# A change to a kernel

A Trainium2 kernel in raw Bass for eight cores. Each change is traced through the code before it is run; then its result is given, and at the end why.

## The inputs

From the reference program:

~~~python
D_MODEL = 1024
BATCH = 1
SEQ = 512
DEPTH = 1
GDN_HEADS = 4
GDN_DK = 64
GDN_DV = 64
GDN_CONV = 4
GDN_CHUNK = 64
MOBA_HEADS = 4
MOBA_HD = 64
MOBA_BLOCK = 256
MOBA_TOPK = 3
MOBA_QCHUNK = 32
MLA_HEADS = 4
MLA_Q_LORA = 192
MLA_KV_LORA = 128
MLA_NOPE = 64
MLA_ROPE = 32
MLA_V = 64
MLA_QBLOCK = 128
ROPE_THETA = 10000.0
S5_GROUP = 16
S5_GROUPS = 16
S5_WIDTH = S5_GROUP * S5_GROUPS
S5_STATE = 64
D_FF = 2816
FFN_CONV = 3
EPS = 1e-6
GDN_W = GDN_HEADS * GDN_DV
MOBA_W = MOBA_HEADS * MOBA_HD
MLA_W = MLA_HEADS * MLA_V
D_MIX = GDN_W + MOBA_W + MLA_W + S5_WIDTH
SPLITS = (GDN_HEADS * GDN_DK, GDN_HEADS * GDN_DK, GDN_W, GDN_W, GDN_HEADS, GDN_HEADS,
          MOBA_W, MOBA_W, MOBA_W,
          MLA_Q_LORA, MLA_KV_LORA, MLA_ROPE,
          S5_WIDTH)
N_IN = sum(SPLITS)
kernel_name = 'hymba_style_hybrid_trunk'
~~~

The reference program's inputs, by name, type and shape, before any split over the cores:

~~~text
x: float32 [1, 512, 1024]
norm1_g: float32 [1, 1024]
w_in: float32 [1, 1024, 2408]
gdn_conv_w: float32 [1, 4, 768]
gdn_a_log: float32 [1, 4]
gdn_dt_bias: float32 [1, 4]
gdn_norm_g: float32 [1, 64]
mla_q_norm_g: float32 [1, 192]
mla_w_uq: float32 [1, 192, 384]
mla_kv_norm_g: float32 [1, 128]
mla_w_ukv: float32 [1, 128, 512]
s5_lam_re: float32 [1, 16, 64]
s5_lam_im: float32 [1, 16, 64]
s5_b_re: float32 [1, 16, 64, 16]
s5_b_im: float32 [1, 16, 64, 16]
s5_c_re: float32 [1, 16, 16, 64]
s5_c_im: float32 [1, 16, 16, 64]
s5_d: float32 [1, 16, 16]
s5_log_dt: float32 [1, 16]
s5_glu_w: float32 [1, 256, 256]
s5_glu_b: float32 [1, 256]
w_out: float32 [1, 1024, 1024]
norm2_g: float32 [1, 1024]
ffn_w_up: float32 [1, 1024, 5632]
ffn_conv_w: float32 [1, 3, 5632]
ffn_w_down: float32 [1, 2816, 1024]
final_norm_g: float32 [1024]
~~~

## The kernel

This version passes the check below. Parts that the changes do not touch are left out, as marked.

~~~python
import math
from contextlib import ExitStack
import numpy as np
import concourse.bass as bass
from concourse import mybir
F32 = mybir.dt.float32
BF16 = mybir.dt.bfloat16
ALU = mybir.AluOpType
ACT = mybir.ActivationFunctionType
AX = mybir.AxisListType
CORES = 8
RING = 3
STRIP = 64
P = 128
L = 512
OWN = L // CORES
HALO = 2
WIN = OWN + HALO
W0 = L - WIN
PAD = WIN
D = 1024
KD = D // P
H = 4
HD = 64
PAIRS = H // 2
CH = 64
NCH = L // CH
QC = 2
QT = QC * CH
CONV = 4
QW = QT + CONV
LEVELS = 6
QLORA, KVLORA, ROPE, MLA_QK = 192, 128, 32, 96
G, GW, NS = 16, 16, 64
ST = G * NS // P
PROBS = 3
BLK = 4
DFF = 2816
JF = DFF // P
UPG = JF // 2
EPS = 1e-6
BIG = 1e30
ROUND = 1.5 * 2.0 ** 23
TWO_PI = (6.28125, 1.9350051879882812e-3, 3.0199159819567529e-7)
A_Q, A_K, A_V, A_Z, A_A, A_B, M_Q, M_K, M_V, C_Q, C_KV, C_KR, S_U = (
    0, 256, 512, 768, 1024, 1028, 1032, 1288, 1544, 1800, 1992, 2120, 2152)
MIX_ORDER = [0, 1, 6, 7, 2, 3, 4, 5]
WEAVE = """
m1.0.1 bt gkk.1 lt0 m2.0.1 lt1 uA:4 gkq.1 uA m1.0.2 lt2 gv.1 lt3 krope.0 uB:2 m2.0.2 uB:2 m1.1.0 uB:2
m1.0.3 uB:2 m1.1.1 z.0 su m2.0.3 m2.1.1 z.1 cq m1.0.4 horner.0 mk0:1 m1.1.2 mk0:2 m2.0.4 mk0:1 m2.1.2 mk0:1
m1.0.5 mk0:1 m1.1.3 mk0:2 m2.0.5 css m2.1.3 bu.0 yt.0 kvss m1.1.4 bu.1 zm:1 guw.0 zm:1 m2.1.4 zm:1 gpt.0 zm m1.1.5 scan.0 rec.0.0 mk1:2
m2.1.5 scan.1 rec.0.1 mk1:1 yt.1 scan.2 mk1:1 rec.0.2 mk1:1 cqn.0 guw.1 rec.0.3 mk1:1 rec.0.4 mk1:2 rec.0.5 mlaq gpt.1 y.0 rec.0.6 gelu.0 mlak0 rec.1.0
mlak1 rec.1.1 kcopy.0 glu.0 glu.1 mlavA gws.0 rec.1.2 mlavB gfin.0 rec.1.3 gout.0 score.0 rec.1.4 gfac.0
score.1 rec.1.5 gouT.0 score.2 diag.0 rec.1.6 out.2 gws.1 out.3 gfin.1 gout.1 gfac.1
pt.0 diag.1 score.3 out.0 pt.1 pv.0 gouT.1 diag.2 score.4 out.1 pt.2 pv.1 diag.3 score.5
pt.3 pv.2 diag.4 score.6 out.4 pt.4 pv.3 diag.5 score.7 out.5
pt.5 pv.4 diag.6 pt.6 pv.5 diag.7 pt.7 pv.6 out.6 pv.7 out.7
"""
CONSTS = [("ident", P), ("zeros", HALO), ("istack", CH), ("blockones", P), ("dmask", CH), ("level", LEVELS * CH),
# ... lines 60 to 65 left out
CONST_COLS = _at
VECS = [("n1", KD), ("n2", KD), ("conv", CONV * 6), ("qn", 2), ("kvn", 1), ("glub", 2), ("sd", 2), ("gn", 1), ("lre", ST),
# ... lines 68 to 72 left out
VEC_COLS = _at
UNIT = 4 * D
IN_UNITS = 6
U_TOK, U_LATE = 2, 5
U_OUT0 = IN_UNITS
U_FFN0 = U_OUT0 + 2
DPU = 4
DOWNS = -(-JF // DPU)
FFN_ORDER = [("up", 0), ("up", 1)]
for _n in range(DOWNS):
    FFN_ORDER += [("up", _g) for _g in (2 * _n + 2, 2 * _n + 3) if _g < UPG] + [("down", _n)]
UNITS = U_FFN0 + len(FFN_ORDER)
WARM = 3
UPW = 96
WIDE, WIDE_GROUPS = 1, 8
WUQ, WUKV, WGLU = 2 * D, 3 * D, 3 * D + 512
def constants(core):
    c = np.zeros((P, CONST_COLS), np.float32)
    def put(name, a):
        c[:a.shape[0], CO[name]:CO[name] + a.shape[1]] = a
# ... lines 93 to 115 left out
    put("ropec", np.tile(np.concatenate([cos, cos]), (4, 1)))
    put("ropes", np.tile(np.concatenate([-sin, sin]), (4, 1)))
# ... lines 118 to 122 left out
def vectors(a):
    v = np.zeros((P, VEC_COLS), np.float32)
    def put(name, arr, row=0, col=0):
        v[row:row + arr.shape[0], VO[name] + col:VO[name] + col + arr.shape[1]] = arr
# ... lines 127 to 134 left out
    put("gn", np.tile(a["gdn_norm_g"][0][:, None], (2, 1)))
# ... lines 136 to 152 left out
    def cols(at, n, width=P):
        t = np.zeros((KD, P, width), np.float32)
        t[:, :, :n] = w_in[:, at:at + n].reshape(KD, P, n)
        return t.transpose(1, 0, 2).reshape(P, KD * width)
    misc = np.zeros((KD, P, P), np.float32)
    for at, col, n in ((0, C_KR, 32), (32, C_KR + 16, 16), (48, C_KR, 16), (64, A_A, 4), (96, A_B, 4)):
        misc[:, :, at:at + n] = w_in[:, col:col + n].reshape(KD, P, n)
    misc = misc.transpose(1, 0, 2).reshape(P, D)
# ... lines 161 to 174 left out
    glu = a["s5_glu_w"][0].reshape(2, P, 256).transpose(1, 0, 2).reshape(P, 512)
# ... lines 176 to 187 left out
_INS = ["x", "norm1_g", "w_in", "gdn_conv_w", "gdn_a_log", "gdn_dt_bias", "gdn_norm_g", "mla_q_norm_g",
# ... lines 189 to 191 left out
def hybrid_core(nc, a):
    ctx = ExitStack()
    with ctx:
        def sb(name, shape, dt=F32):
            return ctx.enter_context(nc.sbuf_tensor(name, shape, dt))
        def sem(name):
            return ctx.enter_context(nc.semaphore(name))
        def sems(name):
            return [sem(f"{name}{p}") for p in range(PAIRS)]
# ... lines 201 to 203 left out
        spare = sb("spare", [P, UNIT])
        hT = sb("hT", [P, KD, PAD + L])
        rstd = sb("rstd", [P, L])
# ... lines 207 to 211 left out
        misc = sb("misc", [P, L])
        rows = sb("rows", [P, L])
# ... lines 214 to 220 left out
        GDN = 4 * 2 * L + 3 * L + 2 * 2 * QT
        expg = [sb(f"expg{p}", [P, QT]) for p in range(PAIRS)]
        glast = [sb(f"glast{p}", [P, NCH]) for p in range(PAIRS)]
        onorm = [sb(f"onorm{p}", [P, 2, QC]) for p in range(PAIRS)]
# ... lines 225 to 237 left out
        BC = 2 * ST * 2 * GW
# ... lines 239 to 253 left out
        arena = sb("arena", [P, PAIRS * GDN + S5T + 4 * ST * WIN])
        gdn = [arena[:, GDN * p:GDN * p + GDN] for p in range(PAIRS)]
# ... lines 256 to 261 left out
        g_all = gkv[:].rearrange("p j t -> p (j t)")[:, 0:JF * OWN].rearrange("p (j t) -> p j t", j=JF)
        rstd_row = gate[:, 0, :]
        def frame(k, first=0, n=L):
            return hT[:, k, PAD + first:PAD + first + n]
        blocks_of, stack_of = [], []
        for p in range(PAIRS):
            at, b, s = 0, {}, {}
            for n in ("KN", "LT", "KW", "KD"):
                b[n] = gdn[p][:, at:at + 2 * L].rearrange("p (c a i) -> p c a i", c=NCH, a=2)
                at += 2 * L
            for n in ("QD", "ATT"):
                b[n] = gdn[p][:, at:at + 2 * QT].rearrange("p (c a i) -> p c a i", c=QC, a=2)
                at += 2 * QT
            BLOCKED = at
            for n in ("DT", "M1", "U"):
                s[n] = gdn[p][:, at:at + L].rearrange("p (c i) -> p c i", c=NCH)
                at += L
            b["Y"] = b["V"] = b["KN"]
            b["W"] = b["LT"]
            s["X"] = s["DT"]
# ... lines 282 to 292 left out
        tmp = s5buf[:, S5T:S5T + 4 * ST * WIN]
        prod = tmp.rearrange("p (m s t) -> p m s t", m=4, s=ST)
        zprod = tmp[:, 0:4 * L].rearrange("p (m s b c) -> p m s b c", m=4, s=ST // 2, b=BLK)
        rotated = s5buf[:, 0:2 * ST * WIN].rearrange("p (r n) -> p r n", r=2)
        apart = s5buf[:, 2 * ST * WIN:3 * ST * WIN].rearrange("p (f m t) -> p f m t", f=2, m=4)
        rot4 = rotated.rearrange("p r (s t) -> p r s t", s=ST)
        late = spare[:]
        k96 = late[0:MLA_QK, 0:H * L].rearrange("p (h t) -> p h t", h=H)
        mlav = late[:, H * L:H * L + D].rearrange("p (b n) -> p b n", b=BLK)
        prob = [late[0:WIN, H * L + D + L * b:H * L + D + L * b + L] for b in range(PROBS - 1)] + [rows[0:WIN, :]]
        ropet = utok[:].rearrange("p b n -> p (b n)").rearrange("p (m t) -> p m t", m=2)
        x2T = utok[:].rearrange("p b n -> p (b n)")[:, 0:KD * WIN].rearrange("p (k t) -> p k t", k=KD)
        junk = mov[:].rearrange("p b n -> p (b n)")
        x2_squares = junk[:, 0:KD * WIN].rearrange("p (k t) -> p k t", k=KD)
        gain = rstd
        swapped = mix[0:32].rearrange("p k t -> p (k t)")[:, 0:L]
        y_sb = gkv[:].rearrange("p j t -> p (j t)")[:, JF * OWN:JF * OWN + L]
        slots = [[ring[:, r, :]] for r in range(RING)] + [[hT[:].rearrange("p k t -> p (k t)")[:, 0:UNIT]], [rot[:], s5w[:, 0:2 * D]]]
        slots += [[arena[:, UNIT * n:UNIT * n + UNIT]] for n in range(4)] + [[spare[:]]]
        S_FRAME, S_S5, S_GDN, S_S5BUF, S_SPARE = RING, RING + 1, RING + 2, RING + 5, RING + 6
        FFN_SLOTS = [S_FRAME, S_S5, S_S5BUF, U_LATE % RING, S_GDN, S_GDN + 1, S_GDN + 2, U_OUT0 % RING, S_SPARE,
                     (U_OUT0 + 1) % RING]
        ps = ctx.enter_context(nc.psum_tensor("ps", [P, 8 * L], F32))
        def bank(b, n=L, at=0):
            return ps[:, b * L + at:b * L + at + n]
        both_parts = ps[:, 4 * L:8 * L].rearrange("p (h q c a i) -> p h q c a i", h=2, q=PAIRS, c=NCH // 2, a=2)
        beta_k = utok[:].rearrange("p b n -> p (b n)").rearrange("p (c a i) -> p c a i", c=NCH, a=2)
        YT = ps[0:CH, 2 * L:4 * L].rearrange("p (c n) -> p c n", c=NCH)
        WB = ps[:, 2 * L:4 * L]
# ... lines 322 to 330 left out
        cleared, identity_set, blocks_clear, pad_clear, masks16 = (sem(n) for n in (
            "constants_set", "identity_set", "blocks_cleared", "pad_cleared", "bf16_masks_ready"))
# ... lines 333 to 338 left out
        pre_ps, pre_act, pre_dve, late_ps, late_act, late_dve = (sems(n) for n in (
            "operands_in_psum", "operands_by_scalar", "operands_by_vector", "outputs_in_psum", "outputs_by_scalar",
            "outputs_by_vector"))
        K_NORMED, DECAY_ARG, BETA_K, LT_DONE, KW_KD_DONE, ATT_DONE, BETA_V = range(1, 8)
        K_SUMS, GAMMA, BETA, KK, KQ, V_TOKENS = range(1, 7)
        K_SQUARES, K_FACTOR, G_LAST, G_EXP, K_HALF, K_BLOCKS, DECAY = range(1, 8)
        U_W, W_T, TRANSITIONS, W_STATE, O_PS, O_T = range(1, 7)
        U_DONE, W_DONE, WT_DONE, PT_DONE, O_SQUARES, O_FACTOR = range(1, 7)
        V_NEW, O_SUMS, O_HALF, O_NORMED, MIXED = range(1, 6)
        GATE_LOGS, GAMMAS, LAST_LESS_GAMMA, BETA_DECAY = range(1, 5)
        qd_ready, vbd_ready, m1_ps, m1_ready, x_ready, yt_ps, invT_ready, m2_ps, kv_ps, state_ready = (sems(n) for n in (
            "qd_blocks", "v_blocks", "m1_ps", "m1_ready", "inverse", "inverse_transposed", "inverse_blocks", "m2_ps",
            "state_ps", "state_ready"))
# ... lines 352 to 359 left out
        (cq_fac, kv_fac, cq_ready, kv_ready, q_copied, krot, kcopy) = (
            sem(n) for n in ("cq_factor", "ckv_factor", "cq_normed", "ckv_normed", "mla_q_copied", "rope_key",
                             "rope_key_copied"))
        sc_ps, sc_max, p_exp, diag_ready, pT_ps, pT_ready, pv_done, attmix = (sem(n) for n in (
            "scores", "scores_max", "prob_exp", "norm_diagonal", "prob_transposed", "probT_ready", "pv_done",
            "attention_mixed"))
# ... lines 366 to 371 left out
        def C(name, w=None, lo=0, hi=P, off=0):
            return const[lo:hi, CO[name] + off:CO[name] + off + (w or dict(CONSTS)[name])]
        def V(name, col=0, n=1, lo=0, hi=P):
            return vec[lo:hi, VO[name] + col:VO[name] + col + n]
        ident, istack = C("ident"), C("istack")
        S = lambda k: s5p[:, k, :]
        def blocks(t, c):
            return t[:, c].rearrange("p a i -> p (a i)")
        def flat(t):
            return t.rearrange("p c i -> p (c i)")
        def half(t, e):
            return t[HD * e:HD * e + HD]
        def ps3(b, n=NCH, at=0):
            return bank(b, n * CH, at).rearrange("p (c i) -> p c i", c=n)
        PARTS = {n: 8 for n in ("misc", "k0", "v0", "k1", "v1", "ckv", "mk0", "mk1", "mvA", "mvB", "uA", "uB")}
        PARTS.update(q=2, su=2, zm=4, cq=2)
        SUB = {"misc": (0, 0), "k0": (0, 1), "v0": (0, 2), "k1": (0, 3), "v1": (1, 0), "q": (1, 1), "ckv": (1, 3),
               "mk0": (5, 0), "mk1": (5, 1), "su": (3, 0), "zm": (4, 0), "cq": (3, 2)}
        SILU = ["k0", "v0", "q", "k1", "v1"]
        SIDE = {"qss": 2, "tok": 3}
        def done(name):
            return (side_done[name], 1) if name in SIDE else (tile_done, TN[name] + 1)
        def used(name):
            return (side_used[name], 1) if name in SIDE else (tile_used[TN[name] % 2], TN[name] // 2 + 1)
        def tile_bank(name):
            return SIDE[name] if name in SIDE else TN[name] % 2
        slot_of = [u % RING if u < U_FFN0 else FFN_SLOTS[(u - U_FFN0) % len(FFN_SLOTS)] for u in range(UNITS)]
        turn = [slot_of[:u + 1].count(slot_of[u]) for u in range(UNITS)]
        def loaded(u):
            return slot_loaded[slot_of[u]], 16 * len(slots[slot_of[u]]) * turn[u]
        def slot(u):
            return slots[slot_of[u]][0]
        def weights_at(u, at, n):
            pieces = slots[slot_of[u]]
            piece, at = divmod(at, UNIT // len(pieces))
            return pieces[piece][:, at:at + n]
        def tile(name):
            return [("proj", (name, i)) for i in range(PARTS.get(name, 1))] + [("evac", name)]
# ... lines 410 to 424 left out
        ORDER = [("rms", 0)] + tile("misc")[:8] + [("s5coef", 0), ("rmssum", 0), ("evac", "misc"), ("norm", 0), ("rows", 0)]
        ORDER += tile("k0") + [("rows", 1)] + tile("v0") + [("rows", 2), ("s5tab", 0)] + tile("q")
        ORDER += [("rows", 3), ("silu", "k0"), ("silu", "v0"), ("silu", "q"), ("identity", 0)] + tile("k1") + tile("tok")
# ... lines 428 to 433 left out
        OUTS = [arg for step, arg in ORDER if step == "out"]
        TILES = [arg for step, arg in ORDER if step == "evac" and arg not in SIDE]
        TN = {n: i for i, n in enumerate(TILES)}
        UNIT_FREE = {0: [done("k1")], 1: [done("ckv")], 2: [done("uB")], 3: [done("cq")], 4: [done("zm")],
                     5: [done("mlavB"), (glu_ps, 2)]}
        for n in range(2):
            UNIT_FREE[U_OUT0 + n] = [(out_done, max(i + 1 + (i == KD - 1) for i, k in enumerate(OUTS) if k // 4 == n))]
        for i, (part, n) in enumerate(FFN_ORDER):
            UNIT_FREE[U_FFN0 + i] = [(up_done if part == "up" else down_done, n + 1)]
        def slot_free(u):
            if turn[u] > 1:
                return UNIT_FREE[max(v for v in range(u) if slot_of[v] == slot_of[u])]
            first = {S_FRAME: [done("mk1")], S_SPARE: [(pv_done, 2 * H)], S_S5: [(y_ps, 1)], S_S5BUF: [(y_ps, 1)]}
            first.update({S_GDN + n: [(late_dve[p], MIXED) for p in range(1 if n == 0 else PAIRS)] for n in range(3)})
            return first.get(slot_of[u], [])
        def head_of(u):
            return u // H, u % H
        SCALE = (HD ** -0.5, MLA_QK ** -0.5)
        wide_free = {}
        last = None
# ... lines 454 to 469 left out
        def _(sp):
            sp.dma_start(n1[:], a["vectors"][:, 0:KD]).then_inc(s_n1, 16)
            for k in range(KD):
                sp.dma_start(frame(k), a["frame"][k]).then_inc(s_x[k], 16)
                if k == 0:
                    sp.dma_start(slot(0)[:, 0:D], a["weights"][0][:, 0:D]).then_inc(first_loaded[0], 16)
            sp.dma_start(vec[:], a["vectors"]).then_inc(s_vec, 16)
            for m in range(1, 3):
                sp.dma_start(slot(0)[:, D * m:D * m + D], a["weights"][0][:, D * m:D * m + D]).then_inc(first_loaded[m], 16)
            sp.dma_start(const[:], a["constants"]).then_inc(s_const, 16)
            sp.dma_start(slot(0)[:, 3 * D:], a["weights"][0][:, 3 * D:]).then_inc(loaded(0)[0], 16)
            for u in range(1, UNITS):
                for s, n in slot_free(u):
                    sp.wait_ge(s, n)
                if u == U_FFN0 + 1:
                    sp.wait_ge(*used("mlaq"))
                    sp.dma_start(x2T.rearrange("p k t -> p (k t)"), a["window"]).then_inc(s_win, 16)
                pieces = slots[slot_of[u]]
                n = UNIT // len(pieces)
                for i, piece in enumerate(pieces):
                    m = n if u < UNITS - 1 else min(n, D * (JF - DPU * (DOWNS - 1)) - n * i)
                    if m > 0:
                        sp.dma_start(piece[:, 0:m], a["weights"][u][:, n * i:n * i + m]).then_inc(loaded(u)[0], 16)
                if u == U_FFN0 + len(FFN_SLOTS):
                    sp.wait_ge(kv_ready, 1)
                    for hf in range(2):
                        sp.dma_start(gain[OWN * hf:OWN * hf + OWN, :],
                                     a["gain"][:, L * hf:L * hf + L].broadcast_to([OWN, L])).then_inc(s_gain, 16)
            sp.wait_ge(y_ready, 1)
            for hf in range(2):
                sp.dma_start(a["out"][:, L * hf:L * hf + L], y_sb[OWN * hf:OWN * hf + OWN, :]).then_inc(s_store, 16)
            sp.wait_ge(s_store, 32)
        @block.tensor
        def _(pe):
            def mm(out, lhsT, rhs, start=True, stop=True):
                return pe.matmul(out, lhsT, rhs, start=start, stop=stop)
            def strips(out, lhsT, rhs, start=True, stop=True):
                for at in range(0, lhsT.shape[-1], STRIP):
                    ins = mm(out[at:at + STRIP], lhsT[:, at:at + STRIP], rhs, start, stop)
                return ins
            def weights_of(name):
                if name in ("misc", "k0", "v0"):
                    pe.wait_ge(first_loaded[SUB[name][1]], 16)
                elif name in SUB:
                    pe.wait_ge(*loaded(SUB[name][0]))
                elif name in ("mvA", "mvB", "uA", "uB"):
                    pe.wait_ge(*loaded(U_TOK))
# ... lines 517 to 591 left out
            def inverse_transposed(p, l, key):
                s = stack_of[p]
                pe.wait_ge(x_ready[p], l + 1)
                if wide_free[key]:
                    pe.wait_ge(*wide_free[key])
                for c in range(NCH):
                    ins = pe.transpose(YT[:, c, :], s["X"][:, c], ident)
                ins.then_inc(yt_ps[p], 1)
            def col(p, c, w=CH, at=0):
                return bank(4 + p, w, at + w * c)
# ... lines 602 to 644 left out
                        ins = strips(bank(6 + p, CH, CH * c), blocks(blocks_of[p]["KN"], NCH - QC + c),
                                     gq[:, p, CH * c:CH * c + CH])
# ... lines 647 to 661 left out
                        ins = strips(col(p, c), blocks(blocks_of[p]["LT"], c), istack if l == 0 else stack_of[p]["X"][:, c])
# ... lines 663 to 701 left out
                    ins = strips(out, blocks(b["KD"], c), s["U"][:, c], True, c == 0)
# ... lines 703 to 719 left out
                        strips(col(p, c), blocks(b["QD"], c), s["state"][:, NCH - QC + c], True, False)
                        ins = strips(col(p, c), blocks(b["ATT"], c), s["vnew"][:, c], False, True)
# ... lines 722 to 726 left out
                        ins = strips(col(p, c, at=P), blocks(blocks_of[p]["QD"], c), istack)
# ... lines 728 to 851 left out
            def halves(lhsT, rhs, start, stop):
                for hf in range(2):
                    ins = mm(bank(0)[OWN * hf:OWN * hf + OWN], lhsT, rhs[hf], start, stop)
                return ins
            def down_part(n, u):
                pe.wait_ge(*loaded(u))
                if n == 0:
                    for k in range(4):
                        for hf in range(2):
                            mm(bank(0, P, P * k)[OWN * hf:OWN * hf + OWN], x2T[:, 4 * hf + k, HALO:WIN], ident, k == 0, False)
                for j in range(DPU * n, min(DPU * n + DPU, JF)):
                    if j % 2 == 0:
                        pe.wait_ge(g_ready, j // 2 + 1)
                    ins = halves(g_all[:, j], [weights_at(u, D * (j % DPU) + L * hf, L) for hf in range(2)], False,
                                 j == JF - 1)
                ins.then_inc(down_done, 1)
# ... lines 868 to 874 left out
        def _(act):
            chain_n = [0]
            def link(ins):
                chain_n[0] += 1
                ins.then_inc(act_step, 1)
                act.wait_ge(act_step, chain_n[0])
            def use_ln_exp():
                act.preload_act_table_set("natural_log_exp_and_others")
            use_ln_exp()
            act.wait_ge(cleared, 5)
            def inverse_blocks(p):
                for e in range(2):
                    act.activation(half(blocks_of[p]["Y"], e)[:, :, e, :], YT[:, :, CH * e:CH * e + CH],
                                   ACT.Copy).then_inc(invT_ready[p], 1)
            conv_n, mask_done = 0, False
            for step, arg in ORDER:
# ... lines 891 to 915 left out
                elif step == "evac":
# ... lines 917 to 934 left out
                    elif name == "qss":
                        act.wait_ge(*done(name))
                        link(act.activation(gqs[:].rearrange("p a t -> p (a t)"), bank(b, PAIRS * QT), ACT.Ln,
                                            bias=fixed[:, 0:1]))
# ... lines 939 to 950 left out
                    elif name in ("uA", "uB"):
                        act.wait_ge(pre_ps[PAIRS - 1], KK)
                        m = 2 * (name == "uB")
                        act.activation(utok[:, m:m + 2].rearrange("p m n -> p (m n)"), bank(b), ACT.Copy).then_inc(free, 1)
                    elif name == "ckv":
                        act.activation(ckv[:], bank(b), ACT.Copy)
                        act.activation(kvs[:], bank(b), ACT.Square).then_inc(free, 1)
                    elif name in ("mk0", "mk1"):
                        act.activation(mok[:, int(name[2])], bank(b), ACT.Copy).then_inc(free, 1)
# ... lines 960 to 979 left out
                    elif name == "mlaq":
                        for h in range(H):
                            e = h % 2
                            act.activation(q96[0:HD, h], bank(b, WIN, WIN * (h // 2))[HD * e:HD * e + HD],
                                           ACT.Copy).then_inc(q_copied, 1)
                    elif name in ("mlak0", "mlak1"):
                        for e in range(2):
                            ins = act.activation(k96[0:HD, 2 * int(name[-1]) + e], bank(b)[HD * e:HD * e + HD], ACT.Copy)
                        ins.then_inc(free, 1)
                    elif name in ("mlavA", "mlavB"):
                        m = 2 * (name == "mlavB")
                        act.activation(mlav[:, m:m + 2].rearrange("p m n -> p (m n)"), bank(b), ACT.Copy).then_inc(free, 1)
                elif step == "silu":
                    name = arg
                    if name in ("k0", "k1"):
                        act.preload_act_table(ACT.Silu)
                    if name == "k0":
                        act.wait_ge(k0_conv, 1)
# ... lines 998 to 1001 left out
                    if name == "q":
                        act.wait_ge(silu_done, SILU.index("q") + 1)
                        act.activation(gqs[:].rearrange("p a t -> p (a t)"), t, ACT.Square).then_inc(qsq, 1)
                elif step == "rows" and arg == 0:
                    act.wait_ge(*used("misc"))
                    act.wait_ge(s_vec, 16)
                    act.activation(aneg[64:68], V("alog", lo=64, hi=68), ACT.Exp)
# ... lines 1009 to 1018 left out
                elif step == "rows" and arg == 2:
# ... lines 1020 to 1022 left out
                    act.wait_ge(row_dve, LAST_LESS_GAMMA)
                    act.activation(rB, rows[0:4, :], ACT.Exp).then_inc(row_act, 1)
                    act.activation(rows[96:100, :], rD, ACT.Exp).then_inc(row_act, 1)
                elif step == "gnorm":
                    p = arg
                    t = flat(stack_of[p]["U"])
                    use_ln_exp()
                    act.wait_ge(silu_done, SILU.index(f"k{p}") + 1)
                    act.activation(t, gk[p], ACT.Square).then_inc(pre_act[p], 1)
                    act.wait_ge(pre_ps[p], K_SUMS)
                    link(act.activation(t, bank(4 + p), ACT.Ln, bias=fixed[:, 0:1]))
                    act.activation(t, t, ACT.Exp, scale=-0.5).then_inc(pre_act[p], 1)
                elif step == "gates":
                    p = arg
                    b, s = blocks_of[p], stack_of[p]
                    act.wait_ge(pre_ps[p], GAMMA)
                    act.activation(glast[p][:], ps3(6 + p)[:, :, CH - 1], ACT.Exp).then_inc(pre_act[p], 1)
                    act.activation(expg[p][:], bank(6 + p, QT, L - QT), ACT.Exp).then_inc(pre_act[p], 1)
                    act.wait_ge(pre_dve[p], K_NORMED)
                    act.wait_ge(blocks_clear, 2)
                    kk = gk[p].rearrange("p (c i) -> p c i", c=NCH)
                    for e in range(2):
                        act.activation(half(b["KN"], e)[:, :, e, :], half(kk, e), ACT.Copy).then_inc(pre_act[p], 1)
                    act.wait_ge(pre_dve[p], DECAY_ARG)
                    act.activation(flat(s["DT"]), flat(s["DT"]), ACT.Exp).then_inc(pre_act[p], 1)
                elif step in ("m1", "yt"):
                    p, l = (arg, LEVELS) if step == "yt" else arg
                    if l:
                        act.wait_ge(yt_ps[p], l)
                        inverse_blocks(p)
                elif step == "guw":
                    p = arg
                    act.wait_ge(late_ps[p], U_W)
                    act.activation(flat(stack_of[p]["U"]), bank(4 + p), ACT.Copy).then_inc(late_act[p], 1)
                    act.activation(blocks_of[p]["W"].rearrange("p c a i -> p (c a i)"), WB, ACT.Copy,
                                   scale=-1.0).then_inc(late_act[p], 1)
                elif step == "gpt":
                    p = arg
                    act.wait_ge(late_ps[p], W_T)
                    act.activation(blocks_of[p]["WT"].rearrange("p c a i -> p (c a i)"), bank(4 + p, 2 * QT),
                                   ACT.Copy).then_inc(late_act[p], 1)
                    act.wait_ge(late_ps[p], TRANSITIONS)
                    n = NCH - 1
                    act.activation(blocks_of[p]["Y"][:, 0:n].rearrange("p c a i -> p (c a i)"), WB[:, 0:P * n],
                                   ACT.Copy).then_inc(late_act[p], 1)
                elif step == "gout":
                    p = arg
                    act.wait_ge(late_ps[p], O_PS)
                    act.activation(flat(stack_of[p]["M1"])[:, 0:QT], bank(4 + p, QT), ACT.Square).then_inc(late_act[p], 1)
                elif step == "gfac":
                    p = arg
                    act.wait_ge(late_dve[p], O_SUMS)
                    link(act.activation(onorm[p][:, 1], onorm[p][:, 0], ACT.Ln, scale=1.0 / HD, bias=fixed[:, 0:1]))
                    act.activation(onorm[p][:, 1], onorm[p][:, 1], ACT.Exp, scale=-0.5).then_inc(late_act[p], 1)
                elif step == "gelu":
                    act.preload_act_table(ACT.Gelu_apprx_tanh)
# ... lines 1079 to 1086 left out
                    use_ln_exp()
                elif step == "score":
                    u = arg
                    m, h = head_of(u)
                    if u == 0:
                        act.wait_ge(*done("cq"))
                    if u >= PROBS:
                        act.wait_ge(pT_ps, u - PROBS + 1)
                    act.wait_ge(sc_max, u + 1)
                    act.activation(prob[u % PROBS], bank(6 + u % 2)[0:WIN], ACT.Exp, bias=smx[:, 1, u:u + 1], scale=SCALE[m],
                                   accum_out=smx[:, 2, u:u + 1]).then_inc(p_exp, 1)
                elif step == "pt":
                    u = arg
                    if u >= 2:
                        act.wait_ge(pv_done, u - 1)
                    act.wait_ge(pT_ps, u + 1)
                    act.activation(probT[:, u % 2].rearrange("p k q -> p (k q)"), bank(0, BLK * WIN),
                                   ACT.Copy).then_inc(pT_ready, 1)
                elif step == "pv" and arg % 2:
                    pr = arg // 2
                    act.wait_ge(pv_done, arg + 1)
                    act.activation(mix[:, 2 + pr], bank(1, WIN), ACT.Copy).then_inc(attmix, 1)
            for p in range(PAIRS):
                act.wait_ge(late_dve[p], MIXED)
            act.wait_ge(x2_ready, 2)
            act.activation(x2_squares, x2T, ACT.Square).then_inc(x2_sq, 1)
            act.wait_ge(row_ps, 1)
            link(act.activation(rstd_row, bank(6, WIN), ACT.Ln, scale=1.0 / D, bias=fixed[:, 0:1]))
            act.activation(rstd_row, rstd_row, ACT.Exp, scale=-0.5).then_inc(row_ready, 1)
            act.preload_act_table(ACT.Silu)
            def tile_of(g, m):
                return m // 2 * JF + 2 * g + m % 2
# ... lines 1119 to 1128 left out
            act.wait_ge(down_done, DOWNS)
            act.activation(junk[:, 0:L], bank(0), ACT.Square, accum_out=stat[:, 2:3]).then_inc(x3_sq, 1)
            act.wait_ge(x3_sum, 1)
            link(act.activation(stat[:, 3:4], bank(1, 1), ACT.Ln, scale=1.0 / D, bias=fixed[:, 0:1]))
            act.activation(stat[:, 3:4], stat[:, 3:4], ACT.Exp, scale=-0.5).then_inc(x3_fac, 1)
        @block.vector
        def _(dve):
            chain_n = [0]
            def link(ins):
                chain_n[0] += 1
                ins.then_inc(dve_step, 1)
                dve.wait_ge(dve_step, chain_n[0])
            def taps(dst, b, at, col, name):
                for tap, back in ((2, 1), (1, 2), (0, 3)):
                    n = dst.shape[1]
                    skip = max(0, back - at)
                    src = k0_raw[:, 0:n - skip] if name == "k0" else bank(b, n - skip, at + skip - back)
                    ins = dve.scalar_tensor_tensor(dst[:, skip:], src,
                                                   V("conv", 6 * tap + col), dst[:, skip:], ALU.mult, ALU.add)
                    if back < 3:
                        link(ins)
                return ins
            def tokc(q, p, e=None):
                v = tok[:] if e is None else tok[64 * e:64 * e + 64]
                return v[:, :, q, p:p + 1].broadcast_to([P if e is None else 64, NCH, CH])
            conv_n = 0
            for step, arg in ORDER:
# ... lines 1156 to 1281 left out
                    dve.tensor_tensor(gk[p], gk[p], flat(s["U"]), ALU.mult).then_inc(pre_dve[p], 1)
# ... lines 1283 to 1302 left out
                        ins = dve.tensor_tensor(hc(half(b["LT"], e)[:, :, e, :]), half(both_parts, e)[:, :, p, :, 0],
                                                hc(half(s["DT"], e)), ALU.mult)
# ... lines 1305 to 1315 left out
                        ins = dve.tensor_tensor(half(b["ATT"], e)[:, :, e, :], half(ps3(6 + p, QC), e),
                                                half(s["DT"], e)[:, NCH - QC:], ALU.mult)
                    ins.then_inc(pre_dve[p], 1)
                elif step == "gv":
                    p = arg
                    dve.wait_ge(pre_ps[p], V_TOKENS)
                    dve.tensor_tensor(stack_of[p]["U"], ps3(4 + p), tokc(1, p), ALU.mult).then_inc(pre_dve[p], 1)
                elif step == "m1":
                    p, l = arg
                    s = stack_of[p]
                    dve.wait_ge(m1_ps[p], l + 1)
                    mask = C("level", CH, off=CH * l).unsqueeze(1).broadcast_to([P, NCH, CH])
                    dve.tensor_tensor(s["M1"], ps3(4 + p), mask, ALU.mult).then_inc(m1_ready[p], 1)
                    if l == 0:
                        dve.wait_ge(m1_ready[p], 1)
                        dve.tensor_tensor(s["X"], istack.unsqueeze(1).broadcast_to([P, NCH, CH]), s["M1"],
                                          ALU.subtract).then_inc(x_ready[p], 1)
# ... lines 1333 to 1336 left out
                    dve.tensor_tensor(s["X"], s["X"], ps3(4 + p), ALU.subtract).then_inc(x_ready[p], 1)
                elif step == "rec":
                    p, c = arg
                    s = stack_of[p]
                    dve.wait_ge(kv_ps[p], c + 1)
                    kv = bank(4 + p, CH, 2 * P + CH * (c % 2))
                    if c == 0:
# ... lines 1344 to 1348 left out
                elif step == "gws":
                    p = arg
                    s = stack_of[p]
                    dve.wait_ge(late_ps[p], W_STATE)
                    dve.wait_ge(late_act[p], U_DONE)
                    dve.tensor_tensor(s["vnew"], s["U"][:, NCH - QC:], ps3(4 + p, QC, 3 * P), ALU.subtract).then_inc(late_dve[p], 1)
                elif step == "gout":
                    p = arg
                    dve.wait_ge(late_act[p], O_SQUARES)
                    dve.reduce_sum(onorm[p][:, 0], stack_of[p]["M1"][:, 0:QC], axis=AX.X).then_inc(late_dve[p], 1)
                elif step == "gfac":
                    p = arg
                    dve.wait_ge(late_act[p], O_FACTOR)
                    for e in range(2):
                        dve.tensor_tensor(half(blocks_of[p]["QD"], e)[:, :, e, :], half(ps3(4 + p, QC), e),
                                          half(onorm[p], e)[:, 1, :].unsqueeze(2).broadcast_to([HD, QC, HD]),
                                          ALU.mult).then_inc(late_dve[p], 1)
                elif step == "gouT":
                    p = arg
                    dve.wait_ge(late_ps[p], O_T)
                    dve.wait_ge(z_ready, 1)
                    dve.scalar_tensor_tensor(mix[:, p], bank(4 + p, WIN, P + QT - WIN), V("gn"), gz[:, p], ALU.mult,
                                             ALU.mult).then_inc(late_dve[p], 1)
                elif step == "z":
                    dve.wait_ge(z_ps, arg + 1)
# ... lines 1374 to 1430 left out
                elif step == "diag":
                    u = arg
                    dve.wait_ge(p_exp, u + 1)
                    if u >= PROBS:
                        dve.wait_ge(pT_ps, u - PROBS + 1)
                    link(dve.reciprocal(smx[:, 3, u:u + 1], smx[:, 2, u:u + 1]))
                    dve.tensor_scalar(diag[:, u % PROBS], C("ident", WIN, hi=WIN), smx[:, 3, u:u + 1], None,
# ... lines 1438 to 1470 left out
        def _(pool):
            chain_n = [0]
            def link(ins):
                chain_n[0] += 1
                ins.then_inc(pool_step, 1)
                pool.wait_ge(pool_step, chain_n[0])
            def copy(out, src):
                return pool.tensor_scalar(out, src, 1.0, 0.0, ALU.mult, ALU.add)
            pool.memset(rows[:], 0.0).then_inc(cleared, 1)
            pool.memset(fixed[:, 0:1], EPS).then_inc(cleared, 1)
            pool.memset(fixed[:, 1:2], math.log(HD ** -0.5)).then_inc(cleared, 1)
            pool.memset(fixed[:, 2:3], 1.0).then_inc(cleared, 1)
            pool.memset(ones[:], 1.0).then_inc(cleared, 1)
            pool.memset(hT[:, :, 0:PAD], 0.0).then_inc(pad_clear, 1)
            for p in range(PAIRS):
                pool.memset(gdn[p][:, 0:BLOCKED], 0.0).then_inc(blocks_clear, 1)
            link(pool.memset(ct.rearrange("p r s g c -> p (r s g c)"), 0.0))
            pool.wait_ge(s_vec, 16)
            for r in range(2):
                for g in range(2):
                    c_nat = V("c", ST * GW * r, ST * GW, lo=NS * g, hi=NS * g + NS).rearrange("p (s c) -> p s c", s=ST)
                    copy(ct[NS * g:NS * g + NS, r, :, g, :], c_nat).then_inc(ct_ready, 1)
                    pool.wait_ge(ct_ready, 2 * r + g + 1)
            for step, arg in ORDER:
# ... lines 1495 to 1521 left out
                elif step == "gates":
                    p = arg
                    pool.wait_ge(pre_act[p], G_EXP)
                    pool.wait_ge(q_ready, 1)
                    pool.wait_ge(blocks_clear, 2)
                    q = gq[:, p].rearrange("p (c i) -> p c i", c=QC)
                    eg = expg[p][:].rearrange("p (c i) -> p c i", c=QC)
                    for e in range(2):
                        pool.tensor_tensor(half(blocks_of[p]["QD"], e)[:, :, e, :], half(q, e), half(eg, e),
                                           ALU.mult).then_inc(qd_ready[p], 1)
# ... lines 1532 to 1578 left out
                        pool.wait_ge(unrot, 2 * arg)
                        m, op = ((0, ALU.add), (2, ALU.subtract))[arg - 1]
                        pool.tensor_tensor(prod[:, m], prod[:, m], prod[:, m + 1], op).then_inc(xs_ready, 1)
                        pool.wait_ge(xs_ready, arg)
                elif step == "kcopy":
                    pool.wait_ge(krot, 1)
                    for h in range(H):
                        copy(k96[HD:MLA_QK, h], misc[0:32]).then_inc(kcopy, 1)
                        pool.wait_ge(kcopy, h + 1)
            pool.wait_ge(sc_ps, H)
            pool.memset(h2T[:, :, WIN:], 0.0).then_inc(cols_clear, 1)
def kernel(**inputs):
    import numpy as _np
# ... lines 1592 to 1598 left out
    for core in range(CORES):
# ... lines 1600 to 1603 left out
    aps = {n: nc.dram_tensor(n, arr.shape, F32, kind="ExternalInput").ap() for n, arr in maps[0].items()}
    aps["out"] = nc.dram_tensor("out", (OWN, D), F32, kind="ExternalOutput").ap()
# ... lines 1606 to 1609 left out
~~~

## The check

Each version is built for the chip and then run in the instruction-level simulator with its race detector on. The run must end, and the outputs must be finite and agree with the reference within bounds. A version can fail by a data race, a semaphore race, a deadlock, NaN or inf, wrong values, a read of memory that it has not written, or a refusal by the build. The simulator fills memory that was never written with NaN and refuses most reads of bytes that still belong to an earlier tile.

## Change 1, to the kernel above

~~~diff
--- before.py
+++ after.py
@@ -48,9 +48,9 @@
 WEAVE = """
 m1.0.1 bt gkk.1 lt0 m2.0.1 lt1 uA:4 gkq.1 uA m1.0.2 lt2 gv.1 lt3 krope.0 uB:2 m2.0.2 uB:2 m1.1.0 uB:2
 m1.0.3 uB:2 m1.1.1 z.0 su m2.0.3 m2.1.1 z.1 cq m1.0.4 horner.0 mk0:1 m1.1.2 mk0:2 m2.0.4 mk0:1 m2.1.2 mk0:1
-m1.0.5 mk0:1 m1.1.3 mk0:2 m2.0.5 css m2.1.3 bu.0 yt.0 kvss m1.1.4 bu.1 zm:1 guw.0 zm:1 m2.1.4 zm:1 gpt.0 zm m1.1.5 scan.0 rec.0.0 mk1:2
-m2.1.5 scan.1 rec.0.1 mk1:1 yt.1 scan.2 mk1:1 rec.0.2 mk1:1 cqn.0 guw.1 rec.0.3 mk1:1 rec.0.4 mk1:2 rec.0.5 mlaq gpt.1 y.0 rec.0.6 gelu.0 mlak0 rec.1.0
-mlak1 rec.1.1 kcopy.0 glu.0 glu.1 mlavA gws.0 rec.1.2 mlavB gfin.0 rec.1.3 gout.0 score.0 rec.1.4 gfac.0
+m1.0.5 mk0:1 m1.1.3 mk0:2 m2.0.5 css m2.1.3 bu.0 yt.0 kvss m1.1.4 bu.1 mk1:3 m2.1.4 guw.0 mk1:3 m1.1.5 cqn.0 mk1:2 gpt.0 scan.0
+m2.1.5 rec.0.0 zm:1 yt.1 scan.1 rec.0.1 zm:1 scan.2 rec.0.2 zm:1 guw.1 rec.0.3 zm:1 rec.0.4 mlak0 rec.0.5 mlak1 kcopy.0 gpt.1 rec.0.6 mlavA y.0 rec.1.0
+gelu.0 mlavB gws.0 rec.1.1 mlaq gfin.0 rec.1.2 glu.0 glu.1 rec.1.3 gout.0 score.0 rec.1.4 gfac.0
 score.1 rec.1.5 gouT.0 score.2 diag.0 rec.1.6 out.2 gws.1 out.3 gfin.1 gout.1 gfac.1
 pt.0 diag.1 score.3 out.0 pt.1 pv.0 gouT.1 diag.2 score.4 out.1 pt.2 pv.1 diag.3 score.5
 pt.3 pv.2 diag.4 score.6 out.4 pt.4 pv.3 diag.5 score.7 out.5
@@ -265,14 +265,14 @@
             return hT[:, k, PAD + first:PAD + first + n]
         blocks_of, stack_of = [], []
         for p in range(PAIRS):
-            at, b, s = 0, {}, {}
-            for n in ("KN", "LT", "KW", "KD"):
-                b[n] = gdn[p][:, at:at + 2 * L].rearrange("p (c a i) -> p c a i", c=NCH, a=2)
-                at += 2 * L
-            for n in ("QD", "ATT"):
-                b[n] = gdn[p][:, at:at + 2 * QT].rearrange("p (c a i) -> p c a i", c=QC, a=2)
-                at += 2 * QT
-            BLOCKED = at
+            at, b, s = 3 * L * p, {}, {}
+            order = ("KN", "LT", "KW", "KD") + ("QD", "ATT")
+            for n in order[4 * p:] + order[:4 * p]:
+                w = QT if n in ("QD", "ATT") else L
+                b[n] = gdn[p][:, at:at + 2 * w].rearrange("p (c a i) -> p c a i", c=w // CH, a=2)
+                at += 2 * w
+            BLOCKED = 4 * 2 * L + 2 * 2 * QT
+            at %= GDN
             for n in ("DT", "M1", "U"):
                 s[n] = gdn[p][:, at:at + L].rearrange("p (c i) -> p c i", c=NCH)
                 at += L
@@ -296,10 +296,9 @@
         rotated = s5buf[:, 0:2 * ST * WIN].rearrange("p (r n) -> p r n", r=2)
         apart = s5buf[:, 2 * ST * WIN:3 * ST * WIN].rearrange("p (f m t) -> p f m t", f=2, m=4)
         rot4 = rotated.rearrange("p r (s t) -> p r s t", s=ST)
-        late = spare[:]
-        k96 = late[0:MLA_QK, 0:H * L].rearrange("p (h t) -> p h t", h=H)
-        mlav = late[:, H * L:H * L + D].rearrange("p (b n) -> p b n", b=BLK)
-        prob = [late[0:WIN, H * L + D + L * b:H * L + D + L * b + L] for b in range(PROBS - 1)] + [rows[0:WIN, :]]
+        k96 = gdn[0][0:MLA_QK, 2 * L:2 * L + H * L].rearrange("p (h t) -> p h t", h=H)
+        mlav = gdn[0][:, BLOCKED:BLOCKED + D].rearrange("p (b n) -> p b n", b=BLK)
+        prob = [t[0:WIN, :] for t in (rows, misc, rstd)]
         ropet = utok[:].rearrange("p b n -> p (b n)").rearrange("p (m t) -> p m t", m=2)
         x2T = utok[:].rearrange("p b n -> p (b n)")[:, 0:KD * WIN].rearrange("p (k t) -> p k t", k=KD)
         junk = mov[:].rearrange("p b n -> p (b n)")
@@ -310,8 +309,9 @@
         slots = [[ring[:, r, :]] for r in range(RING)] + [[hT[:].rearrange("p k t -> p (k t)")[:, 0:UNIT]], [rot[:], s5w[:, 0:2 * D]]]
         slots += [[arena[:, UNIT * n:UNIT * n + UNIT]] for n in range(4)] + [[spare[:]]]
         S_FRAME, S_S5, S_GDN, S_S5BUF, S_SPARE = RING, RING + 1, RING + 2, RING + 5, RING + 6
-        FFN_SLOTS = [S_FRAME, S_S5, S_S5BUF, U_LATE % RING, S_GDN, S_GDN + 1, S_GDN + 2, U_OUT0 % RING, S_SPARE,
+        FFN_SLOTS = [S_SPARE, S_FRAME, S_S5, S_S5BUF, U_LATE % RING, S_GDN + 2, U_OUT0 % RING, S_GDN, S_GDN + 1,
                      (U_OUT0 + 1) % RING]
+        LOADS = [*range(1, U_LATE), U_FFN0, *range(U_LATE, U_FFN0), *range(U_FFN0 + 1, UNITS)]
         ps = ctx.enter_context(nc.psum_tensor("ps", [P, 8 * L], F32))
         def bank(b, n=L, at=0):
             return ps[:, b * L + at:b * L + at + n]
@@ -443,8 +443,9 @@
         def slot_free(u):
             if turn[u] > 1:
                 return UNIT_FREE[max(v for v in range(u) if slot_of[v] == slot_of[u])]
-            first = {S_FRAME: [done("mk1")], S_SPARE: [(pv_done, 2 * H)], S_S5: [(y_ps, 1)], S_S5BUF: [(y_ps, 1)]}
-            first.update({S_GDN + n: [(late_dve[p], MIXED) for p in range(1 if n == 0 else PAIRS)] for n in range(3)})
+            first = {S_FRAME: [done("mk1"), done("zm")], S_S5: [(y_ps, 1)], S_S5BUF: [(y_ps, 1)],
+                     S_GDN: [(sc_ps, 2 * H)], S_GDN + 2: [(kv_ps[1], NCH - 1)],
+                     S_GDN + 1: [(late_dve[0], MIXED), (late_dve[1], MIXED), (pv_done, 2 * H)]}
             return first.get(slot_of[u], [])
         def head_of(u):
             return u // H, u % H
@@ -478,10 +479,10 @@
                 sp.dma_start(slot(0)[:, D * m:D * m + D], a["weights"][0][:, D * m:D * m + D]).then_inc(first_loaded[m], 16)
             sp.dma_start(const[:], a["constants"]).then_inc(s_const, 16)
             sp.dma_start(slot(0)[:, 3 * D:], a["weights"][0][:, 3 * D:]).then_inc(loaded(0)[0], 16)
-            for u in range(1, UNITS):
+            for u in LOADS:
                 for s, n in slot_free(u):
                     sp.wait_ge(s, n)
-                if u == U_FFN0 + 1:
+                if u == U_FFN0 + 3:
                     sp.wait_ge(*used("mlaq"))
                     sp.dma_start(x2T.rearrange("p k t -> p (k t)"), a["window"]).then_inc(s_win, 16)
                 pieces = slots[slot_of[u]]
@@ -491,7 +492,7 @@
                     if m > 0:
                         sp.dma_start(piece[:, 0:m], a["weights"][u][:, n * i:n * i + m]).then_inc(loaded(u)[0], 16)
                 if u == U_FFN0 + len(FFN_SLOTS):
-                    sp.wait_ge(kv_ready, 1)
+                    sp.wait_ge(pT_ps, 2 * H)
                     for hf in range(2):
                         sp.dma_start(gain[OWN * hf:OWN * hf + OWN, :],
                                      a["gain"][:, L * hf:L * hf + L].broadcast_to([OWN, L])).then_inc(s_gain, 16)
@@ -983,11 +984,13 @@
                             act.activation(q96[0:HD, h], bank(b, WIN, WIN * (h // 2))[HD * e:HD * e + HD],
                                            ACT.Copy).then_inc(q_copied, 1)
                     elif name in ("mlak0", "mlak1"):
+                        act.wait_ge(late_ps[0], TRANSITIONS)
                         for e in range(2):
                             ins = act.activation(k96[0:HD, 2 * int(name[-1]) + e], bank(b)[HD * e:HD * e + HD], ACT.Copy)
                         ins.then_inc(free, 1)
                     elif name in ("mlavA", "mlavB"):
                         m = 2 * (name == "mlavB")
+                        act.wait_ge(yt_ps[0], LEVELS)
                         act.activation(mlav[:, m:m + 2].rearrange("p m n -> p (m n)"), bank(b), ACT.Copy).then_inc(free, 1)
                 elif step == "silu":
                     name = arg
@@ -1068,7 +1071,7 @@
                 elif step == "gout":
                     p = arg
                     act.wait_ge(late_ps[p], O_PS)
-                    act.activation(flat(stack_of[p]["M1"])[:, 0:QT], bank(4 + p, QT), ACT.Square).then_inc(late_act[p], 1)
+                    act.activation(flat(stack_of[p]["U"])[:, 0:QT], bank(4 + p, QT), ACT.Square).then_inc(late_act[p], 1)
                 elif step == "gfac":
                     p = arg
                     act.wait_ge(late_dve[p], O_SUMS)
@@ -1090,6 +1093,10 @@
                     m, h = head_of(u)
                     if u == 0:
                         act.wait_ge(*done("cq"))
+                    if u == 1:
+                        act.wait_ge(kcopy, H)
+                    if u == 2:
+                        act.wait_ge(kv_ready, 1)
                     if u >= PROBS:
                         act.wait_ge(pT_ps, u - PROBS + 1)
                     act.wait_ge(sc_max, u + 1)
@@ -1355,7 +1362,7 @@
                 elif step == "gout":
                     p = arg
                     dve.wait_ge(late_act[p], O_SQUARES)
-                    dve.reduce_sum(onorm[p][:, 0], stack_of[p]["M1"][:, 0:QC], axis=AX.X).then_inc(late_dve[p], 1)
+                    dve.reduce_sum(onorm[p][:, 0], stack_of[p]["U"][:, 0:QC], axis=AX.X).then_inc(late_dve[p], 1)
                 elif step == "gfac":
                     p = arg
                     dve.wait_ge(late_act[p], O_FACTOR)
@@ -1483,7 +1490,7 @@
             pool.memset(ones[:], 1.0).then_inc(cleared, 1)
             pool.memset(hT[:, :, 0:PAD], 0.0).then_inc(pad_clear, 1)
             for p in range(PAIRS):
-                pool.memset(gdn[p][:, 0:BLOCKED], 0.0).then_inc(blocks_clear, 1)
+                pool.memset(gdn[p][:, 3 * L * p:3 * L * p + BLOCKED], 0.0).then_inc(blocks_clear, 1)
             link(pool.memset(ct.rearrange("p r s g c -> p (r s g c)"), 0.0))
             pool.wait_ge(s_vec, 16)
             for r in range(2):
@@ -1582,6 +1589,7 @@
                         pool.wait_ge(xs_ready, arg)
                 elif step == "kcopy":
                     pool.wait_ge(krot, 1)
+                    pool.wait_ge(late_ps[0], TRANSITIONS)
                     for h in range(H):
                         copy(k96[HD:MLA_QK, h], misc[0:32]).then_inc(kcopy, 1)
                         pool.wait_ge(kcopy, h + 1)
~~~

### Trace

1. Hunks, in order.
- WEAVE: mk1 before zm, both MLA key tiles and the value tiles before mlaq, y.0 before mlaq.
- Arena: pair 1 stacks move first, its blocks follow; the memset moves too.
- k96, mlav and prob leave `spare` for `gdn[0]`, `rows`, `misc`, `rstd`.
- FFN_SLOTS reordered; new LOADS; `slot_free` changed.
- SP: window load at U_FFN0+3, gain waits for `pT_ps`.
- ACT: waits before mlak, mlav, score 1 and 2; the gout squares move from M1 to U, on DVE too.
- Pool: kcopy waits for TRANSITIONS.

2. Arena. GDN = 4096+1536+512 = 6144. Pair 0: KN 0, LT 1024, KW 2048, KD 3072, QD 4096, ATT 4352, DT 4608, M1 5120, U 5632. Pair 1 starts at 1536: `order[4:] + order[:4]` gives QD 1536, ATT 1792, KN 2048, LT 3072, KW 4096, KD 5120, ending at 6144; `at %= GDN` gives 0, so DT 0, M1 512, U 1024. Nothing overlaps. BLOCKED = 4608 for both, and 6144 mod 6144 does not disturb pair 0, whose `at` is 4608. The memset covers 0..4608 and 1536..6144, exactly the blocks. Block counts are w//CH = 8 and 2, equal to NCH and QC.

3. Slots against the arena. Absolute columns: S_GDN is 0..4096, pair 0's four big blocks. S_GDN+1 is 4096..8192, pair 0's QD, ATT and stacks with pair 1's stacks, QD and ATT. S_GDN+2 is 8192..12288, pair 1's KN, LT, KW, KD.

4. k96 covers pair 0 columns 1024..3072, LT and KW. LT holds W, read by the transition matmuls. Can ACT overwrite it early? `act.wait_ge(late_ps[0], TRANSITIONS)` stands before the write, and PE matmuls complete in program order. Pool has the same wait. Pair 0's KN and KD, still used by rec.0, are outside. WT's location is left out; if it lay in KW this would be wrong, and the printed lines do not settle that.

5. mlav covers 4608..5632, DT and M1. X = DT is last read by `inverse_transposed`, level 6. `act.wait_ge(yt_ps[0], LEVELS)` follows all six. M1 is an operand of the earlier inverse levels. DT as decay serves LT and ATT, both finished before the X overwrite. The old user of M1 later on, gout, now uses U. `state` and `vnew` have left-out definitions; an alias to DT or M1 would be hit. That remains open.

6. U as scratch in gout.0: cols 0..127 of U hold chunks 0 and 1. They are read by rec, c up to 6, and gws reads chunks 6 and 7. ACT waits for `late_ps[p] >= O_PS`, later in PE order than all rec reads. DVE reads `U[:, 0:QC]` after O_SQUARES. It closes even if vnew sits in U[6:8].

7. prob. u = 0,3,6 use rows; 1,4,7 misc; 2,5 rstd. All have 512 columns and 66 rows are taken. misc[0:32] is read by kcopy: does score.1 overwrite it too soon? `act.wait_ge(kcopy, H)` at u == 1 orders it. kcopy waits for krot and late_ps[0] = 3, reached at gpt.0, so there is no cycle. rstd as a norm factor is guarded by kv_ready at u == 2; any cq use precedes mlaq, whose ACT evacuation stands before score.0. rows now gets written at u = 0 rather than 2; its printed users are the gate rows, long before. Reuse at u >= 3 keeps `pT_ps, u - 2`.

8. Gain DMA into rstd now waits for `pT_ps >= 8`, beyond the last reader of prob[2] at u = 5. It is issued after unit U_FFN0+10, and the scores do not depend on it, so nothing cycles.

9. Load order. LOADS = 1..4, U_FFN0, 5, 6, 7, U_FFN0+1 onward: each unit once. FFN_SLOTS has ten entries. Seventeen FFN units give index 0 spare, 1 frame, 2 S5, 3 S5BUF, 4 ring 2, 5 GDN+2, 6 ring 0, 7 GDN, 8 GDN+1, 9 ring 1, then 10 spare again. Order within each slot still follows `turn`, so loaded counts stay right. The spare slot has no first wait; its visible users, late, k96, mlav and prob, are gone. Any use of spare or late in left-out lines cannot be judged.

10. Frame: readers of hT now end with zm instead of mk1. `S_FRAME: [done("mk1"), done("zm")]` names both. Unit 7 waits for done("zm"), unit 6 for done("cq"), unit 4 for done("ckv"). These occur earlier than the out steps needing units 6 and 7.

11. Ring 2. Unit 5 holds WUQ, and mlaq now comes after mlavB; does done("mlavB") free it too early? The second wait `(glu_ps, 2)` is met after glu.0, which follows mlaq in WEAVE on PE. Closed.

12. S_S5 and S_S5BUF wait for y_ps 1, and S_S5 no longer comes after used("mlaq"). mlaq's visible operands are q96 and ropet in utok, not rot or s5buf. The window DMA into utok still waits for used("mlaq"), at index 3. The rotation lines are left out, so a scratch in s5buf cannot be excluded.

13. S_GDN waits for sc_ps 8: the last k96 reader; pair 0's KN and KD are finished earlier on PE. S_GDN+1 waits for both MIXED and pv_done 8, covering mlav, stacks, QD and ATT. gws.1 then reads WT[1]; a WT placed in these four blocks would race. Again the definition is left out.

14. Banks 0 and 1. The last tile is now mlaq, in bank 1, with mlavB before it in bank 0, and pt writes bank 0. pt.0 needs the diagonal, built by DVE after its mlaq work, and p_exp from ACT after its mlavB and mlaq copies. pv.0 in bank 1 comes after pt.0 and follows pT_ready from ACT, behind the mlaq copies. These chains close even if an unseen wait names an old last tile. Same-parity tiles stay ordered because `used` is derived from TN.

15. Deadlock: index 4 waits for glu, 5 for rec.1.6, 6 for the first four outs, 7 for scores. None needs an FFN unit. The up groups start after the mix, so SP runs through.

16. Engine rules: new operands keep start partitions 0 and 64 and stay in SBUF; Pool touches no PSUM. spare already existed, so no space grows.

17. Weighing. No printed line yields a fault. The riskiest new access is mlav over DT and M1 (line that closes it: `act.wait_ge(yt_ps[0], LEVELS)`), next the S_GDN+2 load after kv_ps[1]. Both hang on unseen aliases of state, vnew and WT. The moved gout scratch and the paired layout match these overlays consistently. If something fails, a data race is the likeliest form. The forecast is a pass.

Verdict before the run: it passes the check (chance of passing: 73 in 100).

### Result

The version passed the check.

## Why change 1 passed

A near version failed with a data race:

~~~text
RaceCondition: Single-core race (core 0)
READ(arena) without proper synchronization with prior op WRITE(arena) that updates weights_loaded7 to 16, but this READ only waited on weights_loaded7 >= 0. The prior op is SDMA packets on HWDGE queue of SP (qSPDynamicHW) engines 0,1,2,3,4,5,6,7,8,9,10,11,12,13,14,15 (#29 on engine 0).
Prior Instruction I-94 :  SP DMACopy wait:S[state_ps1]>=7 out=[dt.float32@arena_set+8192:[[16448, 128], [1, 4096]]] in=[dt.float32@weights_set+6815744:[[4096, 128], [1, 4096]]] queue=qSPDynamicHW mode=Copy oob_is_err=True cce_op=AluOpType.bypass single_packet=False ant_dge_precooked=True  update:S[weights_loaded7]+=16
[cut]
~~~

From that version to this one:

~~~diff
--- before.py
+++ after.py
@@ -266,11 +266,10 @@
         blocks_of, stack_of = [], []
         for p in range(PAIRS):
-            at, b, s = (3 * L if p else 0), {}, {}
-            for n in ("KN", "LT", "KW", "KD"):
-                b[n] = gdn[p][:, at:at + 2 * L].rearrange("p (c a i) -> p c a i", c=NCH, a=2)
-                at += 2 * L
-            for n in ("QD", "ATT"):
-                b[n] = gdn[p][:, at:at + 2 * QT].rearrange("p (c a i) -> p c a i", c=QC, a=2)
-                at += 2 * QT
+            at, b, s = 3 * L * p, {}, {}
+            order = ("KN", "LT", "KW", "KD") + ("QD", "ATT")
+            for n in order[4 * p:] + order[:4 * p]:
+                w = QT if n in ("QD", "ATT") else L
+                b[n] = gdn[p][:, at:at + 2 * w].rearrange("p (c a i) -> p c a i", c=w // CH, a=2)
+                at += 2 * w
             BLOCKED = 4 * 2 * L + 2 * 2 * QT
             at %= GDN
~~~

The tightest place is the early reuse of slot `S_GDN + 2`, arena columns 8192 to 12288. Its first load now waits only for `(kv_ps[1], NCH - 1)`, that is 7, where the kernel before the change waited for both pairs' `MIXED`. The wait covers the recurrence matmuls but not the output stage, which still reads and rewrites pair 1's QD and reads its ATT.

The line that keeps this right is `for n in order[4 * p:] + order[:4 * p]:`. For pair 1 it starts at 1536 with QD and ATT. With 6144 added they lie at 7680 to 8192, ending exactly where the slot begins. They belong to `S_GDN + 1`, which waits for `MIXED` of both pairs. Only KN, LT, KW and KD fill 8192 to 12288.

The near version kept QD and ATT last, at 11776 to 12288, and KN at 7680. Its message shows I-94, waiting for `state_ps1` at 7 and writing 4096 columns from arena+8192, followed by an arena read that waited on `weights_loaded7 >= 0`. The reader is not named. In the version that passed, KN, LT, KW and KD lie wholly inside the slot under the same wait, so the racing read must be of pair 1's QD or ATT. The deciding rule comes from code and message: a slot's free wait must follow the last access to every byte in it.

On a chip. No chip run of this version is shown, and a pass in the simulator leaves that open.

The trace in hindsight. The forecast was right. Steps 2, 3 and 13 decided it: pair 1's QD at 1536 and ATT at 1792 fall, with 6144 added, in `S_GDN+1`, and the early load meets only the four big blocks. The trace did not say that block order alone makes the early wait safe.



Steps 4, 5, 9, 12 and 13 rested on left-out definitions or users: WT, state, vnew, `spare`, and the rotation scratch. The pass settles, for the simulator only, that none of these collides with the new loads or tiles.

To carry over. When a load into a reused slot is moved ahead to an earlier semaphore, convert every sub-buffer to absolute columns and check that each one inside the slot has its last access before that semaphore's count, boundary blocks included.
